# A change to a kernel

A Trainium2 kernel in Tile. Each change is traced through the code before it is run; then its result is given, and at the end why.

## The inputs

From the reference program:

~~~python
D_MODEL = 1024
BATCH = 1
SEQ = 256
DEPTH = 2
RWKV_HEADS = 8
RWKV_HEAD_DIM = 64
RWKV_WIDTH = RWKV_HEADS * RWKV_HEAD_DIM
DECAY_LORA = 64
AAA_LORA = 64
GATE_LORA = 128
RWKV_GN_EPS = 64e-5
RWKV_COLS = 3 * RWKV_WIDTH + DECAY_LORA + AAA_LORA + GATE_LORA
CONF_WIDTH = 256
CONF_CONV_WIDTH = 31
CONF_COLS = 2 * CONF_WIDTH
SHORT_WIDTH = 256
SHORT_CONV_WIDTH = 3
SHORT_COLS = 3 * SHORT_WIDTH
N_BRANCHES = 3
GATE_COLS = N_BRANCHES * D_MODEL
IN_COLS = RWKV_COLS + CONF_COLS + SHORT_COLS + GATE_COLS
D_FF = 2816
N_EXPERTS = 8
TOP_K = 2
EXPERT_FF = 2816
MOE_BLOCK = 256
LN_EPS = 1e-5
kernel_name = "hybrid_rwkv7_conformer_shortconv_moe_deepnorm"
~~~

The reference program's inputs, by name, type and shape:

~~~text
x: float32 [1, 256, 1024]
w_in: float32 [2, 1024, 6144]
rwkv_mu: float32 [2, 1792]
rwkv_w0: float32 [2, 512]
rwkv_w2: float32 [2, 64, 512]
rwkv_a0: float32 [2, 512]
rwkv_a2: float32 [2, 64, 512]
rwkv_g2: float32 [2, 128, 512]
rwkv_k_k: float32 [2, 512]
rwkv_k_a: float32 [2, 512]
rwkv_r_k: float32 [2, 8, 64]
rwkv_ln_g: float32 [2, 512]
rwkv_ln_b: float32 [2, 512]
rwkv_w_o: float32 [2, 512, 1024]
conf_dw: float32 [2, 31, 256]
conf_dw_b: float32 [2, 256]
conf_ln_g: float32 [2, 256]
conf_ln_b: float32 [2, 256]
conf_w_o: float32 [2, 256, 1024]
short_dw: float32 [2, 3, 256]
short_w_o: float32 [2, 256, 1024]
w_out: float32 [2, 1024, 1024]
ln1_g: float32 [2, 1024]
ln1_b: float32 [2, 1024]
ffn_w_gate: float32 [1, 1024, 2816]
ffn_w_up: float32 [1, 1024, 2816]
ffn_w_down: float32 [1, 2816, 1024]
moe_router: float32 [1, 1024, 8]
moe_w_gate: float32 [1, 8, 1024, 2816]
moe_w_up: float32 [1, 8, 1024, 2816]
moe_w_down: float32 [1, 8, 2816, 1024]
ln2_g: float32 [2, 1024]
ln2_b: float32 [2, 1024]
~~~

## The kernel

This version passes the check below. Parts that the changes do not touch are left out, as marked.

~~~python
import math
from contextlib import ExitStack
import numpy as np
import concourse.bass as bass
import concourse.bacc as bacc
import concourse.tile as tile
from concourse import mybir
from concourse.bass_utils import run_bass_kernel_spmd
F32 = mybir.dt.float32
F32R = mybir.dt.float32r
U32 = mybir.dt.uint32
I32 = mybir.dt.int32
AF = mybir.ActivationFunctionType
OP = mybir.AluOpType
AX = mybir.AxisListType
PSUM = bass.MemoryType.PSUM
D = 1024
T = 256
DEPTH = 2
NH = 8
CH = 4
FF = 2816
NE = 8
NJ = FF // 256
ALPHA = (2.0 * DEPTH) ** 0.25
# ... lines 26 to 43 left out
def pack(inp):
# ... lines 45 to 91 left out
    wst = np.stack(units)
# ... lines 93 to 104 left out
    lnp = np.stack([np.stack([f[n + "_g"][l], f[n + "_b"][l]]) for l in range(DEPTH) for n in ("ln1", "ln2")])
    router = f["moe_router"][0].reshape(8, 128, NE).transpose(1, 0, 2)
    arr = {
        "xtok": x.reshape(2, 128, D),
        "xT": x.T.reshape(8, 128, T).transpose(1, 0, 2),
        "wst": wst, "par": par, "lora": lora, "lnp": lnp, "router": router,
    }
    return {k: np.ascontiguousarray(v) for k, v in arr.items()}
class Net:
    A_TAGS = ("a", "Pi", "QR", "XV", "r", "k", "kk", "v", "RH")
    def __init__(self, ctx, tc, A, out, dbg=None, stop=None):
        self.ctx, self.tc, self.nc, self.A, self.out = ctx, tc, tc.nc, A, out
        self.dbg, self.stop = dbg or {}, stop
        nc = tc.nc
        self.unit = 0
        self.cst = ctx.enter_context(tc.tile_pool(name="cst", bufs=1))
        self.act = ctx.enter_context(tc.tile_pool(name="act", bufs=1))
        self.ring = ctx.enter_context(tc.tile_pool(name="ring", bufs=RING))
        self.hl = ctx.enter_context(tc.tile_pool(name="hl", bufs=HL))
        self.psA = ctx.enter_context(tc.tile_pool(name="psA", bufs=3, space=PSUM))
        self.psB = ctx.enter_context(tc.tile_pool(name="psB", bufs=5, space=PSUM))
        self.rings = [(self.ring, RING)]
        self.hls = [(self.hl, HL)]
        self.nhl = 0
    def dump(self, name, ap):
        if name in self.dbg:
            self.nc.sync.dma_start(self.dbg[name], ap)
    def pa(self):
        return self.psA.tile([128, 512], F32, name="pa")
    def pb(self):
        return self.psB.tile([128, 512], F32, name="pb")
    def fetch(self):
        pool = self.pick(self.rings, self.unit)
        raw = pool.tile([128, 2048], F32, name="raw")
        self.nc.sync.dma_start(raw, self.A["wst"][self.unit])
        self.unit += 1
        return raw
# ... lines 142 to 147 left out
    def split(self, src):
        pool = self.pick(self.hls, self.nhl)
        self.nhl += 1
        hi = pool.tile([128, 1024], F32R, name="hi")
        self.nc.scalar.copy(hi, src)
        lo = pool.tile([128, 1024], F32R, name="lo")
        self.nc.vector.tensor_sub(lo, src, hi)
        return hi, lo
    def halves(self):
        raw = self.fetch()
        for h in range(2):
            yield self.split(raw[:, h * 1024:(h + 1) * 1024])
    def mm3(self, out, lh, ll, rh, rl, start, stop):
        mm = self.nc.tensor.matmul
        mm(out, lhsT=lh, rhs=rh, start=start, stop=False)
        mm(out, lhsT=lh, rhs=rl, start=False, stop=False)
        mm(out, lhsT=ll, rhs=rh, start=False, stop=stop)
    def stt(self, out, a, s, b, op0=OP.mult, op1=OP.add):
        self.nc.vector.scalar_tensor_tensor(out, a, s, b, op0=op0, op1=op1)
    def hilo(self, pool, src, shape, name, bufs=None):
        hi = pool.tile(shape, F32R, name=name + "h", bufs=bufs)
        lo = pool.tile(shape, F32R, name=name + "l", bufs=bufs)
        self.nc.scalar.copy(hi, src)
        self.nc.vector.tensor_sub(lo, src, hi)
        return hi, lo
    def constants(self):
        with self.tc.tile_pool(name="tmpc", bufs=1, side="right") as tp:
            self.constants_(tp)
    def constants_(self, tp):
        nc, cst, A = self.nc, self.cst, self.A
        jp = tp.tile([128, 128], I32, name="jp")
        nc.gpsimd.iota(jp, pattern=[[1, 128]], base=0, channel_multiplier=-1)
# ... lines 180 to 186 stand in the diff
        nc.gpsimd.iota(si, pattern=[[0, 1]], base=0, channel_multiplier=1)
        tf = tp.tile([128, 128], F32, name="tf")
        nc.vector.tensor_copy(tf, ti)
        pf = tp.tile([128, 1], F32, name="pf")
        nc.vector.tensor_copy(pf, si)
        half = tp.tile([128, 1], F32, name="half")
        nc.vector.tensor_scalar(half, pf, 64.0, None, op0=OP.is_ge)
        sf = tp.tile([128, 1], F32, name="sf")
        self.stt(sf, half, -64.0, pf)
        mask = cst.tile([128, 128], F32, name="mask")
        self.mask = mask
        nc.vector.tensor_scalar(mask[:, 0:64], tf[:, 0:64], sf, None, op0=OP.is_gt)
        nc.vector.tensor_scalar(mask[:, 64:128], tf[:, 0:64], sf, None, op0=OP.is_ge)
        sb = tp.tile([128, 1], F32, name="sb")
        ci = tp.tile([128, 1], I32, name="ci")
        nc.vector.tensor_single_scalar(ci, si, 4, op=OP.logical_shift_right)
        nc.vector.tensor_single_scalar(ci, ci, 3, op=OP.bitwise_and)
        nc.vector.tensor_copy(sb, ci)
        tb = tp.tile([128, 64], F32, name="tb")
        tbi = tp.tile([128, 64], I32, name="tbi")
        nc.gpsimd.iota(tbi, pattern=[[1, 4], [0, 16]], base=0, channel_multiplier=0)
        nc.vector.tensor_copy(tb, tbi)
        m1 = cst.tile([128, 64], F32, name="m1")
        m2 = cst.tile([128, 64], F32, name="m2")
        s2 = tp.tile([128, 1], F32, name="s2")
        t2 = tp.tile([128, 64], F32, name="t2")
        nc.vector.tensor_scalar(s2, sb, 2.0, None, op0=OP.is_ge)
        nc.vector.tensor_scalar(t2, tb, 2.0, None, op0=OP.is_ge)
        nc.vector.tensor_scalar(m2, t2, s2, None, op0=OP.is_gt)
        nc.vector.tensor_scalar(m1, tb, sb, None, op0=OP.is_gt)
        nc.vector.tensor_sub(m1, m1, m2)
        self.m1, self.m2 = m1, m2
        self.od = cst.tile([128, 1], F32, name="od")
        nc.vector.tensor_single_scalar(ci, si, 1, op=OP.bitwise_and)
        nc.vector.tensor_copy(self.od, ci)
        self.ev = cst.tile([128, 1], F32, name="ev")
        nc.vector.tensor_scalar(self.ev, self.od, -1.0, 1.0, op0=OP.mult, op1=OP.add)
        self.nev = cst.tile([128, 1], F32, name="nev")
        nc.vector.tensor_scalar(self.nev, self.ev, -1.0, None, op0=OP.mult)
        eyei = tp.tile([128, 256], I32, name="eyei")
        nc.gpsimd.iota(eyei, pattern=[[1, 16], [-1, 16]], base=0, channel_multiplier=0)
        self.eye = cst.tile([128, 16, 16], F32, name="eye")
        nc.vector.tensor_scalar(self.eye.rearrange("p a b -> p (a b)"), eyei, 0.0, None, op0=OP.is_equal)
        self.bd = cst.tile([128, 128], F32, name="bd")
# ... lines 231 to 233 left out
        self.bdm = cst.tile([128, 128], F32, name="bdm")
        nc.vector.tensor_scalar(self.bdm, self.bd, 1.0 / 64.0, None, op0=OP.mult)
        self.hs = cst.tile([128, 4, 8], F32, name="hs")
# ... lines 237 to 240 left out
        self.hsm = cst.tile([128, 4, 8], F32, name="hsm")
        nc.vector.tensor_scalar(self.hsm, self.hs, 1.0 / 64.0, None, op0=OP.mult)
        pt = self.pb()
        self.hsT = cst.tile([8, 4, 128], F32, name="hsT")
        for i in range(4):
            nc.tensor.transpose(pt[0:8, i * 128:(i + 1) * 128], self.hs[:, i, :], self.ident)
        nc.scalar.copy(self.hsT.rearrange("p a b -> p (a b)"), pt[0:8, :])
        self.onc = cst.tile([128, 128], F32, name="onc")
        nc.vector.memset(self.onc, 1.0 / 256.0)
        self.rst = cst.tile([128, 256], F32, name="rst")
        nc.vector.memset(self.rst, 1.0)
        nc.vector.memset(self.rst.rearrange("p (c t) -> p c t", t=64)[:, :, 0:1], 0.0)
        self.Sbd = [cst.tile([128, 4, 2, 64], F32, name=f"Sbd{i}") for i in range(2)]
        for t in self.Sbd:
            nc.vector.memset(t, 0.0)
        self.eps = cst.tile([128, 2], F32, name="eps")
        nc.vector.memset(self.eps[:, 0:1], LN_EPS)
        nc.vector.memset(self.eps[:, 1:2], GN_EPS)
        self.par = cst.tile([128, DEPTH, NPAR], F32, name="par")
# ... lines 260 to 267 left out
    def load_x(self):
        nc, A = self.nc, self.A
        with self.tc.tile_pool(name="xin", bufs=1) as xp:
            xf = xp.tile([128, 8, T], F32, name="xf")
            nc.scalar.dma_start(xf, A["xT"])
            self.xTh = self.act.tile([128, 8, T], F32R, name="xTh")
            self.xTl = self.act.tile([128, 8, T], F32R, name="xTl")
# ... lines 275 to 279 left out
        hi, lo = hl
# ... lines 281 to 284 left out
        ps = self.pa()
        for c, hl in enumerate(self.halves()):
            self.proj(ps[:, c * 256:(c + 1) * 256], hl)
        return ps
    def mixer(self, l):
        nc, tc = self.nc, self.tc
        W, WA_ = self.rwb, self.rw
        def t4(name, dt=F32, bufs=None):
            return (WA_ if name in self.A_TAGS else W).tile([128, 4, T], dt, name=name, bufs=bufs)
        lora = self.ring.tile([128, 2048], F32, name="raw")[:, 0:1024]
        nc.sync.dma_start(lora, self.A["lora"][l])
        dst = {"r": t4("r"), "k": t4("k"), "v": t4("v")}
# ... lines 297 to 299 left out
            t = W.tile([128, T], F32, name="sh", bufs=2)
# ... lines 301 to 306 left out
        Pi = t4("Pi")
        g = t4("g")
        def lora_part():
# ... lines 310 to 313 left out
            for i in range(0, 4, 2):
# ... lines 315 to 318 left out
                for j in range(2):
                    nc.scalar.activation(a[:, i + j], ps[:, j * T:(j + 1) * T], AF.Sigmoid,
                                         bias=self.p(l, "a0", i + j))
            for i in range(0, 4, 2):
# ... lines 323 to 326 left out
                for j in range(2):
                    nc.scalar.activation(sig[:, i + j], ps[:, j * T:(j + 1) * T], AF.Sigmoid,
                                         bias=self.p(l, "w0", i + j))
# ... lines 330 to 352 left out
        kk = t4("kk")
# ... lines 354 to 357 left out
        ps = self.pb()
# ... lines 359 to 363 left out
        QR = WA_.tile([128, 4, CH, 2, 64], F32, name="QR")
        BK = [W.tile([128, 4, 2, 64], F32, name="BK", bufs=5) for _ in range(CH)]
# ... lines 366 to 368 left out
            t = W.tile([128, T], F32, name="sh", bufs=2)
# ... lines 370 to 394 left out
        XV = WA_.tile([128, CH, NH, 64], F32, name="XV")
# ... lines 396 to 412 left out
        M = W.tile([128, 2, 2, NH, 128], F32, name="M")
# ... lines 414 to 423 left out
        for c in range(CH):
# ... lines 425 to 427 left out
            BKt.append(W.tile([128, NH, 64], F32, name="BK", bufs=5))
            nc.scalar.copy(BKt[c].rearrange("p h t -> p (h t)"), ps)
        self.dump(f"M{l}", M)
        y = WA_.tile([128, 16, 32], F32, name="kk")
        for q in range(4):
            par = 1 if q < 2 else 0
            src = M[32 * q:32 * q + 32, par].rearrange("p c h t -> p (c h) t")
            src = src[:, :, 32 * (q % 2):32 * (q % 2) + 32].rearrange("p s (b t) -> p t s b", b=2)
# ... lines 436 to 440 left out
        tmp = W.tile([128, 256], F32, name="tmpT")
# ... lines 442 to 446 left out
        TT = WA_.tile([128, 16, 64], F32, name="r")
# ... lines 448 to 450 left out
        for dstT, view in ((TT, "p t s -> p t s"), (TN, "p t s -> p s t")):
            E = WA_.tile([128, 16, 2, 16], F32, name="RH")
            src = Tm if dstT is TT else Tm.rearrange("p t s -> p s t")
# ... lines 454 to 477 left out
        U = W.tile([128, 16, 64], F32, name="tmp", bufs=2)
        for b, ps in enumerate(sysmm(LT[0], TN)):
# ... lines 480 to 486 left out
        U = W.tile([128, 16, 64], F32, name="tmp", bufs=2)
        for b, ps in enumerate(sysmm(LT[1], TN)):
# ... lines 489 to 496 left out
        for c in range(CH):
# ... lines 498 to 517 left out
            if c + 1 < CH:
# ... lines 519 to 524 left out
                pv = ps[:, 0:256].rearrange("p (a t) -> p a t", a=4)
# ... lines 526 to 556 left out
        ps = self.pb()
        for i in range(4):
            nc.tensor.matmul(ps[0:8, 0:T], lhsT=self.hsm[:, i], rhs=sq[:, i], start=i == 0, stop=i == 3)
        rs = W.tile([8, T], F32, name="d2")
# ... lines 561 to 581 left out
        self.xo = []
# ... lines 583 to 586 left out
    def fill(self, l):
        nc, tc = self.nc, self.tc
        self.ybc = self.act.tile([128, 8, T], F32, name="ybc")
        yc = self.act.tile([128, 8, T], F32, name="ga")
        with tc.tile_pool(name="fl", bufs=1) as W:
            u = W.tile([128, 2, T + 30], F32, name="u")
            nc.gpsimd.memset(u[:, :, 0:30], 0.0)
            for i, pair in enumerate(PROJ_B):
                ps = self.proj2()
                sg = W.tile([128, T], F32, name="sg", bufs=2)
# ... lines 597 to 601 left out
            for i, pair in enumerate(PROJ_C):
                ps = self.proj2()
                if i < 2:
                    sg = W.tile([128, T], F32, name="sg", bufs=2)
# ... lines 606 to 612 left out
            for n in range(8):
                ps = self.proj2()
                nc.scalar.activation(self.ybc[:, n], ps[:, 0:T], AF.Sigmoid)
                nc.scalar.activation(yc[:, n], ps[:, T:2 * T], AF.Sigmoid)
            self.ysh, self.ysl = self.hilo(W, sy, [128, 2, T], "ys")
            cv = W.tile([128, 2, T], F32, name="cv")
            for i in range(2):
                nc.vector.tensor_scalar(cv[:, i], u[:, i, 0:T], self.p(l, "dw", 31 * i), self.p(l, "dw_b", i),
                                        op0=OP.mult, op1=OP.add)
                for j in range(1, 31):
                    self.stt(cv[:, i], u[:, i, j:j + T], self.p(l, "dw", 31 * i + j), cv[:, i])
            ps = self.pa()
# ... lines 625 to 630 left out
            ps = self.pa()
            for i in range(2):
                nc.tensor.matmul(ps[:, 0:T], lhsT=self.onc, rhs=sq[:, i], start=i == 0, stop=i == 1)
            rs = W.tile([128, T], F32, name="sg", bufs=2)
            nc.scalar.activation(rs, ps[:, 0:T], AF.Sqrt, bias=self.eps[:, 0:1])
            nc.vector.reciprocal(rs, rs)
            for i in range(2):
                nc.vector.tensor_mul(cv[:, i], cv[:, i], rs)
                nc.vector.tensor_scalar(cv[:, i], cv[:, i], self.p(l, "cln_g", i), self.p(l, "cln_b", i),
                                        op0=OP.mult, op1=OP.add)
            nc.scalar.activation(sq, cv, AF.Sigmoid)
            nc.vector.tensor_mul(cv, cv, sq)
            self.dump(f"cv{l}", cv)
            self.ych, self.ycl = self.hilo(W, cv, [128, 2, T], "ys")
            for o, yh, yl in ((yc, self.ysh, self.ysl), (self.ybc, self.ych, self.ycl)):
                for hn, (hi, lo) in enumerate(self.halves()):
                    for n in range(0, 4, 2):
                        ps = self.pa()
                        for j in range(2):
                            for k in range(2):
                                s = slice(((n + j) * 2 + k) * 128, ((n + j) * 2 + k + 1) * 128)
                                self.mm3(ps[:, j * T:(j + 1) * T], hi[:, s], lo[:, s], yh[:, k], yl[:, k], k == 0, k == 1)
                        r = o[:, 4 * hn + n:4 * hn + n + 2].rearrange("p a t -> p (a t)")
                        nc.vector.tensor_mul(r, r, ps)
                        if o is self.ybc:
                            r2 = yc[:, 4 * hn + n:4 * hn + n + 2].rearrange("p a t -> p (a t)")
                            nc.vector.tensor_add(r, r, r2)
        self.ga = self.act.tile([128, 8, T], F32, name="ga")
        for n in range(4):
            ps = self.proj2()
            nc.scalar.activation(self.ga[:, 2 * n:2 * n + 2].rearrange("p a t -> p (a t)"), ps, AF.Sigmoid)
    def merge(self, l):
        nc = self.nc
        mh = self.rw.tile([128, 8, T], F32R, name="QR")
        ml = self.rw.tile([128, 8, T], F32R, name="XV")
        for g in range(2):
            raw = self.fetch()
            for hn in range(2):
                hi, lo = self.split(raw[:, hn * 1024:(hn + 1) * 1024])
                n = 4 * g + 2 * hn
                ps = self.pa()
                for j in range(2):
                    for k in range(4):
                        s = slice((j * 4 + k) * 128, (j * 4 + k + 1) * 128)
                        self.mm3(ps[:, j * T:(j + 1) * T], hi[:, s], lo[:, s], self.yah[:, k], self.yal[:, k],
                                 k == 0, k == 3)
                s = slice(n, n + 2)
                t = self.rw.tile([128, 2, T], F32, name="RH")
                nc.vector.tensor_mul(t, ps.rearrange("p (a t) -> p a t", a=2), self.ga[:, s])
                nc.vector.tensor_add(t, t, self.ybc[:, s])
                nc.scalar.copy(mh[:, s], t)
                nc.vector.tensor_sub(ml[:, s], t, mh[:, s])
        self.acc = [self.pb() for _ in range(4)]
        hl = []
        for u in range(4):
# ... lines 686 to 726 stand in the diff
                k = 4 * g + j
# ... lines 728 to 743 stand in the diff
            hl2 = W.tile([128, 2, T], F32R, name="hl2", bufs=3)
            for f in range(2):
                ps = self.proj2()
                sg = W.tile([128, T], F32, name="fs", bufs=2)
                nc.scalar.activation(sg, ps[:, 0:T], AF.Silu)
                nc.vector.tensor_mul(sg, sg, ps[:, T:2 * T])
                nc.scalar.copy(hh[:, f], sg)
                nc.vector.tensor_sub(hl2[:, f], sg, hh[:, f])
            todo.append((j, hh, hl2, list(self.halves())))
            if self.acc is None:
                self.acc = [self.pb() for _ in range(4)]
            if 1 <= j < NJ - 1:
# ... lines 756 to 846 stand in the diff
            for m in range(2):
                nc.tensor.transpose(ps[:, m * 128:(m + 1) * 128], oh[:, m, i * 128:(i + 1) * 128], self.identr)
            nc.scalar.copy(oht[:, i], ps[:, 0:T])
# ... lines 850 to 888 stand in the diff
                for u in range(2):
                    raw = self.fetch()
                    for h in range(2):
                        hi, lo = self.split(raw[:, h * 1024:(h + 1) * 1024])
                        for kk in range(2):
                            k = 4 * u + 2 * h + kk
                            s = slice(kk * 512, (kk + 1) * 512)
                            self.mm3(ps, got[0][e % 2][:, k], got[1][e % 2][:, k], hi[:, s], lo[:, s], k == 0, k == 7)
                sg = W.tile([128, 256], F32, name="fs", bufs=2)
# ... lines 898 to 904 stand in the diff
                    nc.tensor.transpose(pt[:, f * 128:(f + 1) * 128], sg[:, f * 128:(f + 1) * 128], self.ident)
                hh = W.tile([128, 2, 128], F32R, name="hh", bufs=2)
                hl2 = W.tile([128, 2, 128], F32R, name="hl2", bufs=2)
                pv = pt[:, 0:256].rearrange("p (a t) -> p a t", a=2)
                nc.scalar.copy(hh, pv)
# ... lines 910 to 986 stand in the diff
        self.load_x()
# ... lines 988 to 993 stand in the diff
                self.mixer(l)
            with tc.tile_pool(name=f"ring{l}", bufs=RING2, reuse_waits="tile") as R, \
# ... lines 996 to 1034 stand in the diff
    A, feed = {}, {}
    for k, v in arrays.items():
        feed[f"in_{k}"] = v
        A[k] = nc.dram_tensor(f"in_{k}", v.shape, mybir.dt.from_np(v.dtype), kind="ExternalInput").ap()
    out = nc.dram_tensor("out_0_dram", (2, 128, D), F32, kind="ExternalOutput").ap()
    with tile.TileContext(nc) as tc:
        with ExitStack() as ctx:
            Net(ctx, tc, A, out).run()
    r = run_bass_kernel_spmd(nc, [feed], core_ids=[0])
    return r.results[0]["out_0_dram"].reshape(1, T, D)
~~~

## The check

Each version is built for the chip and then run in the instruction-level simulator with its race detector on. The run must end, and the outputs must be finite and agree with the reference within bounds. A version can fail by a data race, a semaphore race, a deadlock, NaN or inf, wrong values, a read of memory that it has not written, or a refusal by the build. The simulator fills memory that was never written with NaN and refuses most reads of bytes that still belong to an earlier tile. Tile gives a tile its slot at its first write; tiles of one tag take their slots in the order in which the code first writes them, while other ready work may be reordered; a deadlock over slots is found when the kernel is built.

## Change 1, to the kernel above

~~~diff
--- before.py
+++ after.py
@@ -180,7 +180,7 @@
         self.ident = cst.tile([128, 128], F32, name="ident")
         nc.vector.tensor_scalar(self.ident, jp, 0.0, None, op0=OP.is_equal)
         self.upper = cst.tile([128, 128], F32, name="upper")
-        nc.vector.tensor_scalar(self.upper, jp, 0.0, None, op0=OP.is_gt)
+        nc.vector.tensor_scalar(self.upper, jp, 0.0, None, op0=OP.is_ge)
         ti = tp.tile([128, 128], I32, name="ti")
         nc.gpsimd.iota(ti, pattern=[[0, 2], [1, 64]], base=0, channel_multiplier=0)
         si = tp.tile([128, 1], I32, name="si")
@@ -686,41 +686,50 @@
             hl += list(self.halves())
             for k in (2 * u, 2 * u + 1):
                 self.out_mm(mh[:, k, 0:128], ml[:, k, 0:128], hl[k], 0, k, 7)
-        for k in range(8):
-            self.out_mm(mh[:, k, 128:256], ml[:, k, 128:256], hl[k], 1, k, 7)
-    def out_mm(self, lh, ll, hl, m, k, last):
         for n in range(2):
+            for k in range(8):
+                self.out_mm(mh[:, k, 128:256], ml[:, k, 128:256], hl[k], 1, k, 7, (n,))
+    def out_mm(self, lh, ll, hl, m, k, last, ns=(0, 1)):
+        for n in ns:
             s = slice(n * 512, (n + 1) * 512)
             self.mm3(self.acc[2 * m + n], lh, ll, hl[0][:, s], hl[1][:, s], k == 0, k == last)
     def ln_rows(self, idx, pool, names=("lnG", "lnB")):
         G = pool.tile([128, D], F32, name=names[0])
         B = pool.tile([128, D], F32, name=names[1])
-        for t, j in ((G, 0), (B, 1)):
-            row = self.A["lnp"][idx, j]
-            self.nc.gpsimd.dma_start(t, bass.AP(tensor=row.tensor, offset=row.offset, ap=[[0, 128], [1, D]]))
+        self.row_load(G, idx, 0)
+        self.row_load(B, idx, 1)
         return G, B
-    def norm(self, m, src, G, B, pool):
-        nc = self.nc
+    def row_load(self, t, idx, j):
+        row = self.A["lnp"][idx, j]
+        self.nc.gpsimd.dma_start(t, bass.AP(tensor=row.tensor, offset=row.offset, ap=[[0, 128], [1, D]]))
+    def norm(self, m, src, G, B):
+        nc, cst = self.nc, self.cst
         x = self.xt[m]
+        st = cst.tile([128, 2, 6], F32, name="st", bufs=2)
         for n in range(2):
             s = slice(n * 512, (n + 1) * 512)
-            self.stt(x[:, s], self.xo[m][:, s], ALPHA, src[n])
-        st = pool.tile([128, 2, 6], F32, name="st", bufs=2)
+            if src is not None:
+                self.stt(x[:, s], self.xo[m][:, s], ALPHA, src[n])
+            nc.vector.bn_stats(st[:, n], x[:, s])
+        mv = cst.tile([128, 2], F32, name="mv", bufs=2)
+        nc.vector.bn_aggr(mv, st)
+        rs = cst.tile([128, 1], F32, name="rs", bufs=2)
+        nc.scalar.activation(rs, mv[:, 1:2], AF.Sqrt, bias=self.eps[:, 0:1])
         for n in range(2):
-            nc.vector.bn_stats(st[:, n], x[:, n * 512:(n + 1) * 512])
-        mv = pool.tile([128, 2], F32, name="mv", bufs=2)
-        nc.vector.bn_aggr(mv, st)
-        rs = pool.tile([128, 1], F32, name="rs", bufs=2)
-        nc.scalar.activation(rs, mv[:, 1:2], AF.Sqrt, bias=self.eps[:, 0:1])
+            s = slice(n * 512, (n + 1) * 512)
+            self.stt(x[:, s], x[:, s], mv[:, 0:1], G[:, s], OP.subtract, OP.mult)
         nc.vector.reciprocal(rs, rs)
-        nc.vector.tensor_scalar(x, x, mv[:, 0:1], rs, op0=OP.subtract, op1=OP.mult)
-        nc.vector.tensor_mul(x, x, G)
-        nc.vector.tensor_add(x, x, B)
-    def to_T(self, m):
+        for n in range(2):
+            s = slice(n * 512, (n + 1) * 512)
+            self.stt(x[:, s], x[:, s], rs, B[:, s])
+    def to_T(self, m, dst=None):
         nc = self.nc
-        if m == 0:
-            self.xTh = self.act.tile([128, 8, T], F32R, name="xTh")
-            self.xTl = self.act.tile([128, 8, T], F32R, name="xTl")
+        if dst is None:
+            if m == 0:
+                self.xTh = self.act.tile([128, 8, T], F32R, name="xTh")
+                self.xTl = self.act.tile([128, 8, T], F32R, name="xTl")
+            c = slice(m * 128, (m + 1) * 128)
+            dst = self.xTh[:, :, c], self.xTl[:, :, c]
         for g in range(2):
             ps = self.pa()
             for j in range(4):
@@ -728,16 +737,15 @@
                 nc.tensor.transpose(ps[:, j * 128:(j + 1) * 128], self.xt[m][:, k * 128:(k + 1) * 128], self.ident)
             pv = ps.rearrange("p (a t) -> p a t", a=4)
             s = slice(4 * g, 4 * g + 4)
-            c = slice(m * 128, (m + 1) * 128)
-            nc.scalar.copy(self.xTh[:, s, c], pv)
-            nc.vector.tensor_sub(self.xTl[:, s, c], pv, self.xTh[:, s, c])
+            nc.scalar.copy(dst[0][:, s], pv)
+            nc.vector.tensor_sub(dst[1][:, s], pv, dst[0][:, s])
     def ffn(self, l, W):
         nc = self.nc
         self.acc = None
-        def down(m, j, hh, hl2, wd):
+        def down(m, j, hh, hl2, wd, ns=(0, 1)):
             for f in range(2):
                 s = slice(m * 128, (m + 1) * 128)
-                self.out_mm(hh[:, f, s], hl2[:, f, s], wd[f], m, 2 * j + f, 2 * NJ - 1)
+                self.out_mm(hh[:, f, s], hl2[:, f, s], wd[f], m, 2 * j + f, 2 * NJ - 1, ns)
         todo = []
         for j in range(NJ):
             hh = W.tile([128, 2, T], F32R, name="hh", bufs=3)
@@ -756,91 +764,102 @@
                 for m in range(2):
                     down(m, *todo[0])
                 todo.pop(0)
-        for m in range(2):
+        for t in todo:
+            down(0, *t)
+        for n in range(2):
             for t in todo:
-                down(m, *t)
-    def router(self, W):
-        nc = self.nc
-        tf = W.tile([128, 8, NE], F32, name="rt")
+                down(1, *t, (n,))
+    def route_consts(self):
+        nc, C = self.nc, self.cst
+        tf = C.tile([128, 8, NE], F32, name="rt")
         nc.gpsimd.dma_start(tf, self.A["router"])
-        rh, rl = self.hilo(W, tf, [128, 8, NE], "rt")
-        io8i = W.tile([128, NE], I32, name="io8i")
-        nc.gpsimd.iota(io8i, pattern=[[1, NE]], base=0, channel_multiplier=0)
-        io8 = W.tile([128, NE], F32, name="io8")
-        nc.vector.tensor_copy(io8, io8i)
-        sel = W.tile([128, 2, NE], F32, name="sel")
-        wt = self.wt = W.tile([128, 2, NE], F32, name="wt")
-        for m in range(2):
-            c = slice(m * 128, (m + 1) * 128)
-            ps = self.pa()
-            for k in range(8):
-                self.mm3(ps[:, 0:NE], self.xTh[:, k, c], self.xTl[:, k, c], rh[:, k], rl[:, k], k == 0, k == 7)
-            lg = W.tile([128, NE], F32, name="lg", bufs=2)
-            nc.vector.tensor_copy(lg, ps[:, 0:NE])
-            top = W.tile([128, 8], F32, name="top", bufs=2)
-            nc.vector.max(top, lg)
-            idx = W.tile([128, 8], U32, name="idx", bufs=2)
-            nc.vector.max_index(idx, top, lg)
-            xf = W.tile([128, 2], F32, name="idxf", bufs=2)
-            nc.vector.tensor_copy(xf, idx[:, 0:2])
-            ex = W.tile([128, 4], F32, name="ex", bufs=2)
-            nc.vector.tensor_scalar(ex[:, 0:2], top[:, 0:2], top[:, 0:1], None, op0=OP.subtract)
-            nc.scalar.activation(ex[:, 0:2], ex[:, 0:2], AF.Exp)
-            nc.vector.tensor_add(ex[:, 2:3], ex[:, 0:1], ex[:, 1:2])
-            nc.vector.reciprocal(ex[:, 2:3], ex[:, 2:3])
-            nc.vector.tensor_scalar(ex[:, 0:2], ex[:, 0:2], ex[:, 2:3], None, op0=OP.mult)
-            oh = W.tile([128, 2, NE], F32, name="oh", bufs=2)
-            for j in range(2):
-                nc.vector.tensor_scalar(oh[:, j], io8, xf[:, j:j + 1], None, op0=OP.is_equal)
-            nc.vector.tensor_add(sel[:, m], oh[:, 0], oh[:, 1])
-            nc.vector.tensor_scalar(wt[:, m], oh[:, 0], ex[:, 0:1], None, op0=OP.mult)
-            self.stt(wt[:, m], oh[:, 1], ex[:, 1:2], wt[:, m])
-        ones = W.tile([128, 128], F32, name="ones")
-        nc.vector.memset(ones, 1.0)
-        pos = self.pos = W.tile([128, 2, NE], F32, name="pos")
-        for m in range(2):
-            ps = self.pa()
-            if m:
-                nc.tensor.matmul(ps[:, 0:NE], lhsT=ones, rhs=sel[:, 0], start=True, stop=False)
-            nc.tensor.matmul(ps[:, 0:NE], lhsT=self.upper, rhs=sel[:, m], start=m == 0, stop=True)
-            nc.vector.tensor_scalar(pos[:, m], ps[:, 0:NE], 1.0, None, op0=OP.add)
-        nc.vector.tensor_mul(pos, pos, sel)
-        nc.vector.tensor_scalar(pos, pos, -1.0, None, op0=OP.add)
+        self.rt = C.tile([128, 8, 2, NE], F32R, name="rthl")
+        nc.scalar.copy(self.rt[:, :, 0], tf)
+        nc.vector.tensor_sub(self.rt[:, :, 1], tf, self.rt[:, :, 0])
+        it = C.tile([128, 128], I32, name="it")
+        nc.gpsimd.iota(it, pattern=[[1, 128]], base=0, channel_multiplier=0)
+        self.io8 = C.tile([128, NE], F32, name="io8")
+        nc.vector.tensor_copy(self.io8, it[:, 0:NE])
+        self.slot = C.tile([128, 128], F32, name="slot")
+        nc.vector.tensor_scalar(self.slot, it, 1.0, None, op0=OP.add)
+        self.ones = C.tile([128, 128], F32, name="ones")
+        nc.vector.memset(self.ones, 1.0)
+        self.identr = C.tile([128, 128], F32R, name="identr")
+        nc.vector.tensor_copy(self.identr, self.ident)
+        self.sel = C.tile([128, 2, NE], F32, name="sel")
+        self.pos = C.tile([128, 2, NE], F32, name="pos")
+        self.wt = C.tile([128, 2, NE], F32, name="wt")
+        self.top = C.tile([128, 2, 8], F32, name="top")
+        self.oh8 = C.tile([128, 2, 2, NE], F32, name="oh8")
+        self.lg = C.tile([128, 2, NE], F32, name="lg")
+        self.xkh = self.xkl = None
+    def route(self, m, xh, xl):
+        nc, C = self.nc, self.cst
+        ps = self.pa()
+        for k in range(8):
+            r = self.rt[:, k].rearrange("p a e -> p (a e)")
+            nc.tensor.matmul(ps[:, 0:2 * NE], lhsT=xh[:, k], rhs=r, start=k == 0, stop=False)
+            nc.tensor.matmul(ps[:, 0:2 * NE], lhsT=xl[:, k], rhs=r, start=False, stop=k == 7)
+        nc.vector.tensor_reduce(self.lg[:, m], ps[:, 0:2 * NE].rearrange("p (a e) -> p e a", a=2), axis=AX.X, op=OP.add)
+        nc.vector.max(self.top[:, m], self.lg[:, m])
+        idx = C.tile([128, 8], U32, name="idx", bufs=2)
+        nc.vector.max_index(idx, self.top[:, m], self.lg[:, m])
+        xf = C.tile([128, 2], F32, name="idxf", bufs=2)
+        nc.vector.tensor_copy(xf, idx[:, 0:2])
+        for j in range(2):
+            nc.vector.tensor_scalar(self.oh8[:, m, j], self.io8, xf[:, j:j + 1], None, op0=OP.is_equal)
+        nc.vector.tensor_add(self.sel[:, m], self.oh8[:, m, 0], self.oh8[:, m, 1])
+        ps = self.pa()
+        if m:
+            nc.tensor.matmul(ps[:, 0:NE], lhsT=self.ones, rhs=self.sel[:, 0], start=True, stop=False)
+        nc.tensor.matmul(ps[:, 0:NE], lhsT=self.upper, rhs=self.sel[:, m], start=m == 0, stop=True)
+        nc.vector.tensor_mul(self.pos[:, m], ps[:, 0:NE], self.sel[:, m])
+    def weights(self):
+        nc, C = self.nc, self.cst
         ps = self.pa()
         for m in range(2):
-            nc.tensor.matmul(ps[:, 0:NE], lhsT=ones, rhs=sel[:, m], start=m == 0, stop=m == 1)
-        most = W.tile([128, 1], F32, name="most")
+            nc.tensor.matmul(ps[:, 0:NE], lhsT=self.ones, rhs=self.sel[:, m], start=m == 0, stop=m == 1)
+        most = C.tile([128, 1], F32, name="most")
         nc.vector.tensor_reduce(most, ps[:, 0:NE], axis=AX.X, op=OP.max)
-        self.most = W.tile([128, 1], I32, name="mosti")
+        self.most = C.tile([128, 1], I32, name="mosti")
         nc.vector.tensor_copy(self.most, most)
-        slot = self.slot = W.tile([128, 128], F32, name="slot")
-        sli = W.tile([128, 128], I32, name="sli")
-        nc.gpsimd.iota(sli, pattern=[[1, 128]], base=0, channel_multiplier=0)
-        nc.vector.tensor_copy(slot, sli)
-        self.identr = W.tile([128, 128], F32R, name="identr")
-        nc.vector.tensor_copy(self.identr, self.ident)
-        self.dump("pos", pos)
-        self.dump("wt", wt)
+        ex = C.tile([128, 2, 2], F32, name="ex")
+        for m in range(2):
+            nc.vector.tensor_scalar(ex[:, m], self.top[:, m, 0:2], self.top[:, m, 0:1], None, op0=OP.subtract)
+        nc.scalar.activation(ex, ex, AF.Exp)
+        den = C.tile([128, 2], F32, name="den")
+        nc.vector.tensor_add(den, ex[:, :, 0], ex[:, :, 1])
+        nc.vector.reciprocal(den, den)
+        for m in range(2):
+            nc.vector.tensor_scalar(ex[:, m], ex[:, m], den[:, m:m + 1], None, op0=OP.mult)
+            nc.vector.tensor_scalar(self.wt[:, m], self.oh8[:, m, 0], ex[:, m, 0:1], None, op0=OP.mult)
+            self.stt(self.wt[:, m], self.oh8[:, m, 1], ex[:, m, 1:2], self.wt[:, m])
+        self.dump("pos", self.pos)
+        self.dump("wt", self.wt)
     def gather(self, es, W):
         nc = self.nc
         n = len(es)
         oh = W.tile([128, 2, n * 128], F32R, name="ohm", bufs=2)
-        for i, e in enumerate(es):
-            for m in range(2):
+        for m in range(2):
+            for i, e in enumerate(es):
                 nc.vector.tensor_scalar(oh[:, m, i * 128:(i + 1) * 128], self.slot, self.pos[:, m, e:e + 1], None,
                                         op0=OP.is_equal)
         xeh = [W.tile([128, 8, 128], F32R, name="xeh", bufs=3) for _ in es]
         xel = [W.tile([128, 8, 128], F32R, name="xel", bufs=3) for _ in es]
-        for k in range(8):
+        for kp in range(4):
             ps = self.pa()
-            for m in range(2):
+            for kk in range(2):
+                k = 2 * kp + kk
                 s = slice(k * 128, (k + 1) * 128)
-                nc.tensor.matmul(ps[:, 0:n * 128], lhsT=self.xkh[:, m, s], rhs=oh[:, m], start=m == 0, stop=False)
-                nc.tensor.matmul(ps[:, 0:n * 128], lhsT=self.xkl[:, m, s], rhs=oh[:, m], start=False, stop=m == 1)
+                o = ps[:, kk * 256:kk * 256 + n * 128]
+                for m in range(2):
+                    nc.tensor.matmul(o, lhsT=self.xkh[:, m, s], rhs=oh[:, m], start=m == 0, stop=False)
+                    nc.tensor.matmul(o, lhsT=self.xkl[:, m, s], rhs=oh[:, m], start=False, stop=m == 1)
+            pv = ps.rearrange("p (k i t) -> p k i t", k=2, t=128)
             for i in range(n):
-                r = ps[:, i * 128:(i + 1) * 128]
-                nc.scalar.copy(xeh[i][:, k], r)
-                nc.vector.tensor_sub(xel[i][:, k], r, xeh[i][:, k])
+                q = slice(2 * kp, 2 * kp + 2)
+                nc.scalar.copy(xeh[i][:, q], pv[:, :, i])
+                nc.vector.tensor_sub(xel[i][:, q], pv[:, :, i], xeh[i][:, q])
         oht = W.tile([128, n, T], F32R, name="oht", bufs=2)
         for i in range(n):
             ps = self.psA.tile([128, 512], F32R, name="pa")
@@ -850,39 +869,38 @@
         return xeh, xel, oht
     def moe(self, W):
         nc = self.nc
-        self.xkh = self.act.tile([128, 2, D], F32R, name="xTh")
-        self.xkl = self.act.tile([128, 2, D], F32R, name="xTl")
-        for m in range(2):
-            nc.scalar.copy(self.xkh[:, m], self.xt[m])
-            nc.vector.tensor_sub(self.xkl[:, m], self.xt[m], self.xkh[:, m])
-        acc = self.act.tile([128, 2, D], F32, name="ybc")
-        nc.gpsimd.memset(acc, 0.0)
-        self.macc = acc
+        acc = self.macc
         got = None
         pend = None
-        def down(j, hh, hl2, wd, Y):
+        def down(j, hh, hl2, wd, Y, ns=(0, 1)):
             for f in range(2):
-                for n in range(2):
+                for n in ns:
                     s = slice(n * 512, (n + 1) * 512)
                     self.mm3(Y[n], hh[:, f], hl2[:, f], wd[f][0][:, s], wd[f][1][:, s], j == 0 and f == 0,
                              j == NJ - 1 and f == 1)
-        def scatter(e, Y, oht):
-            yh = W.tile([128, D], F32R, name="yh", bufs=1)
-            yl = W.tile([128, D], F32R, name="yl", bufs=1)
-            for n in range(2):
+        def scatter(e, Y, oht, ns=(0, 1)):
+            for n in ns:
                 s = slice(n * 512, (n + 1) * 512)
-                nc.scalar.copy(yh[:, s], Y[n])
-                nc.vector.tensor_sub(yl[:, s], Y[n], yh[:, s])
-            for m in range(2):
-                for n in range(2):
-                    s = slice(n * 512, (n + 1) * 512)
+                yh = W.tile([128, 512], F32R, name="yh", bufs=2)
+                yl = W.tile([128, 512], F32R, name="yl", bufs=2)
+                nc.scalar.copy(yh, Y[n])
+                nc.vector.tensor_sub(yl, Y[n], yh)
+                for m in range(2):
                     ps = self.pb()
-                    nc.tensor.matmul(ps, lhsT=oht[:, m * 128:(m + 1) * 128], rhs=yh[:, s], start=True, stop=False)
-                    nc.tensor.matmul(ps, lhsT=oht[:, m * 128:(m + 1) * 128], rhs=yl[:, s], start=False, stop=True)
+                    nc.tensor.matmul(ps, lhsT=oht[:, m * 128:(m + 1) * 128], rhs=yh, start=True, stop=False)
+                    nc.tensor.matmul(ps, lhsT=oht[:, m * 128:(m + 1) * 128], rhs=yl, start=False, stop=True)
                     self.stt(acc[:, m, s], ps, self.wt[:, m, e:e + 1], acc[:, m, s])
         for e in range(NE):
             if e % 2 == 0:
                 got = self.gather((e, e + 1), W)
+            if e == 0:
+                self.weights()
+                for m in range(2):
+                    nc.scalar.mul(acc[:, m], self.xt[m], ALPHA)
+            if e == NE // 2:
+                pend()
+                pend = None
+                self.spill(W)
             Y = None
             for j in range(NJ):
                 ps = self.pa()
@@ -898,7 +916,8 @@
                 nc.scalar.activation(sg, ps[:, 0:256], AF.Silu)
                 nc.vector.tensor_mul(sg, sg, ps[:, 256:512])
                 wd = list(self.halves())
-                if pend is not None:
+                last = e == NE - 1 and j == NJ - 1
+                if pend is not None and not last:
                     pend()
                 pt = self.pb()
                 for f in range(2):
@@ -910,77 +929,74 @@
                 nc.vector.tensor_sub(hl2, pv, hh)
                 if Y is None:
                     Y = [self.pb(), self.pb()]
-                def pend(j=j, hh=hh, hl2=hl2, wd=wd, Y=Y, e=e, oht=got[2][:, e % 2]):
-                    down(j, hh, hl2, wd, Y)
+                before = pend
+                def pend(ns=(0, 1), j=j, hh=hh, hl2=hl2, wd=wd, Y=Y, e=e, oht=got[2][:, e % 2]):
+                    down(j, hh, hl2, wd, Y, ns)
                     if j == NJ - 1:
-                        scatter(e, Y, oht)
-        pend()
-    def spill(self):
-        nc, tc = self.nc, self.tc
+                        scatter(e, Y, oht, ns)
+        for n in range(2):
+            before((n,))
+            pend((n,))
+    def spill(self, W):
+        nc, tc, K = self.nc, self.tc, self.cst
         most = nc.values_load(self.most[0:1, 0:1], min_val=0, max_val=T)
-        base = self.unit - 3 * NJ * NE
+        base = self.unit - 3 * NJ * (NE // 2)
         wst = self.A["wst"]
+        pos = K.tile([128, 2, NE], F32, name="spos")
+        wt = K.tile([128, 2, NE], F32, name="swt")
+        tmp = K.tile([128, 2, NE - 1], F32, name="rot")
+        oh = W.tile([128, 2, 128], F32R, name="ohm", bufs=2)
+        xe = W.tile([128, 8, 128], F32, name="xeh", bufs=3)
+        oht = W.tile([128, T], F32, name="oht", bufs=2)
+        ya = W.tile([128, D], F32, name="xel", bufs=3)
+        raw = [W.tile([128, D], F32, name=n, bufs=3) for n in ("xeh", "xeh", "xel", "xel")]
+        sg = W.tile([128, 256], F32, name="fs", bufs=2)
+        h = W.tile([128, 2, 128], F32, name="hh", bufs=2)
+        ps, pt = self.pa(), self.pb()
+        pr = self.psA.tile([128, 512], F32R, name="pa")
         with tc.If(most > 128):
-            with tc.tile_pool(name="sp", bufs=1) as W:
-                pos = W.tile([128, 2, NE], F32, name="pos")
-                wt = W.tile([128, 2, NE], F32, name="wt")
-                nc.vector.tensor_scalar(pos, self.pos, -128.0, None, op0=OP.add)
-                nc.vector.tensor_copy(wt, self.wt)
-                with tc.For_i(0, NE, 1) as e:
-                    oh = W.tile([128, 2, 128], F32, name="oh")
-                    xe = W.tile([128, 8, 128], F32, name="xe")
-                    oht = W.tile([128, T], F32, name="oht")
-                    ya = W.tile([128, D], F32, name="ya")
-                    nc.vector.memset(ya, 0.0)
+            nc.vector.tensor_scalar(pos, self.pos, -128.0, None, op0=OP.add)
+            nc.vector.tensor_copy(wt, self.wt)
+            with tc.For_i(0, NE, 1) as e:
+                nc.vector.memset(ya, 0.0)
+                for m in range(2):
+                    nc.vector.tensor_scalar(oh[:, m], self.slot, pos[:, m, 0:1], None, op0=OP.is_equal)
+                for k in range(8):
                     for m in range(2):
-                        nc.vector.tensor_scalar(oh[:, m], self.slot, pos[:, m, 0:1], None, op0=OP.is_equal)
-                    for k in range(8):
-                        ps = self.pa()
-                        for m in range(2):
-                            nc.tensor.matmul(ps[:, 0:128], lhsT=self.xo[m][:, k * 128:(k + 1) * 128], rhs=oh[:, m],
-                                             start=m == 0, stop=m == 1)
-                        nc.scalar.copy(xe[:, k], ps[:, 0:128])
-                    ps = self.pa()
-                    for m in range(2):
-                        nc.tensor.transpose(ps[:, m * 128:(m + 1) * 128], oh[:, m], self.ident)
-                    nc.scalar.copy(oht, ps[:, 0:T])
-                    for j in range(NJ):
-                        ps = self.pa()
-                        raw = []
-                        for u in range(3):
-                            r = W.tile([128, 2048], F32, name="sraw", bufs=3)
-                            src = wst[bass.ds(e * (3 * NJ) + (base + 3 * j + u), 1)]
-                            nc.sync.dma_start(r, src.rearrange("a p c -> p (a c)"))
-                            raw.append(r)
-                        for k in range(8):
-                            u, kk = divmod(k, 4)
-                            nc.tensor.matmul(ps, lhsT=xe[:, k], rhs=raw[u][:, kk * 512:(kk + 1) * 512],
-                                             start=k == 0, stop=k == 7)
-                        sg = W.tile([128, 256], F32, name="sfs")
-                        nc.scalar.activation(sg, ps[:, 0:256], AF.Silu)
-                        nc.vector.tensor_mul(sg, sg, ps[:, 256:512])
-                        pt = self.pb()
+                        s = slice(k * 128, (k + 1) * 128)
+                        nc.tensor.matmul(ps[:, 0:128], lhsT=self.xkh[:, m, s], rhs=oh[:, m], start=m == 0, stop=False)
+                        nc.tensor.matmul(ps[:, 0:128], lhsT=self.xkl[:, m, s], rhs=oh[:, m], start=False, stop=m == 1)
+                    nc.scalar.copy(xe[:, k], ps[:, 0:128])
+                for m in range(2):
+                    nc.tensor.transpose(pr[:, m * 128:(m + 1) * 128], oh[:, m], self.identr)
+                nc.scalar.copy(oht, pr[:, 0:T])
+                for j in range(NJ):
+                    for u in range(6):
+                        src = wst[bass.ds(e * (3 * NJ) + (base + 3 * j + u // 2), 1)]
+                        w = raw[u % 4]
+                        nc.sync.dma_start(w, src[:, :, u % 2 * D:(u % 2 + 1) * D].rearrange("a p c -> p (a c)"))
+                        if u < 4:
+                            for kk in range(2):
+                                nc.tensor.matmul(ps, lhsT=xe[:, 2 * u + kk], rhs=w[:, kk * 512:(kk + 1) * 512],
+                                                 start=u + kk == 0, stop=u + kk == 4)
+                    nc.scalar.activation(sg, ps[:, 0:256], AF.Silu)
+                    nc.vector.tensor_mul(sg, sg, ps[:, 256:512])
+                    for f in range(2):
+                        nc.tensor.transpose(pt[:, f * 128:(f + 1) * 128], sg[:, f * 128:(f + 1) * 128], self.ident)
+                    nc.scalar.copy(h.rearrange("p f t -> p (f t)"), pt[:, 0:256])
+                    for n in range(2):
                         for f in range(2):
-                            nc.tensor.transpose(pt[:, f * 128:(f + 1) * 128], sg[:, f * 128:(f + 1) * 128], self.ident)
-                        h = W.tile([128, 2, 128], F32, name="sh")
-                        nc.scalar.copy(h.rearrange("p f t -> p (f t)"), pt[:, 0:256])
-                        for n in range(2):
-                            pt = self.pb()
-                            for f in range(2):
-                                nc.tensor.matmul(pt, lhsT=h[:, f],
-                                                 rhs=raw[2][:, f * 1024 + n * 512:f * 1024 + (n + 1) * 512],
-                                                 start=f == 0, stop=f == 1)
-                            nc.vector.tensor_add(ya[:, n * 512:(n + 1) * 512], pt, ya[:, n * 512:(n + 1) * 512])
-                    for m in range(2):
-                        for n in range(2):
-                            s = slice(n * 512, (n + 1) * 512)
-                            ps = self.pb()
-                            nc.tensor.matmul(ps, lhsT=oht[:, m * 128:(m + 1) * 128], rhs=ya[:, s], start=True, stop=True)
-                            self.stt(self.macc[:, m, s], ps, wt[:, m, 0:1], self.macc[:, m, s])
-                    for t in (pos, wt):
-                        tmp = W.tile([128, 2, NE - 1], F32, name="rot")
-                        nc.vector.tensor_copy(tmp, t[:, :, 1:NE])
-                        nc.vector.tensor_copy(t[:, :, 0:NE - 1], tmp)
+                            nc.tensor.matmul(pt, lhsT=h[:, f], rhs=raw[f][:, n * 512:(n + 1) * 512],
+                                             start=f == 0, stop=f == 1)
+                        nc.vector.tensor_add(ya[:, n * 512:(n + 1) * 512], pt, ya[:, n * 512:(n + 1) * 512])
+                for m in range(2):
+                    for n in range(2):
+                        s = slice(n * 512, (n + 1) * 512)
+                        nc.tensor.matmul(pt, lhsT=oht[:, m * 128:(m + 1) * 128], rhs=ya[:, s], start=True, stop=True)
+                        self.stt(self.macc[:, m, s], pt, wt[:, m, 0:1], self.macc[:, m, s])
+                for t in (pos, wt):
+                    nc.vector.tensor_copy(tmp, t[:, :, 1:NE])
+                    nc.vector.tensor_copy(t[:, :, 0:NE - 1], tmp)
     def run(self):
         nc, tc = self.nc, self.tc
         self.constants()
@@ -988,6 +1004,7 @@
         dram = self.ctx.enter_context(tc.tile_pool(name="dram", bufs=1, space=bass.MemoryType.DRAM))
         self.xsave = dram.tile([2, 128, D], F32, name="xsave")
         for l in range(DEPTH):
+            moe = l % 2
             rw = ExitStack()
             self.rw = W = rw.enter_context(tc.tile_pool(name=f"rw{l}", bufs=1, side="right", reuse_waits="tile"))
             with tc.tile_pool(name=f"rwb{l}", bufs=1, reuse_waits="tile") as self.rwb:
@@ -996,39 +1013,52 @@
                     tc.tile_pool(name=f"hl{l}", bufs=HL2, reuse_waits="tile") as H:
                 self.rings.append((R, RING2))
                 self.hls.append((H, HL2))
+                if moe:
+                    self.route_consts()
                 self.merge(l)
                 G, B = self.ln_rows(2 * l, W, ("kk", "v"))
                 x = self.act.tile([128, 2, D], F32, name="ga")
                 self.xt = [x[:, m] for m in range(2)]
+                if moe:
+                    self.macc = self.act.tile([128, 2, D], F32, name="ybc")
+                    kh, kl = [self.act.tile([128, 2, D], F32R, name=n) for n in ("xTh", "xTl")]
                 for m in range(2):
-                    self.norm(m, [self.acc[2 * m], self.acc[2 * m + 1]], G, B, W)
-                    self.to_T(m)
+                    self.norm(m, [self.acc[2 * m], self.acc[2 * m + 1]], G, B)
+                    if not moe:
+                        self.to_T(m)
+                    else:
+                        xT = [W.tile([128, 8, 128], F32R, name=n) for n in (("a", "Pi"), ("r", "k"))[m]]
+                        self.to_T(m, xT)
+                        nc.scalar.copy(kh[:, m], self.xt[m])
+                        nc.vector.tensor_sub(kl[:, m], self.xt[m], kh[:, m])
+                        self.route(m, *xT)
                 self.dump(f"x1{l}0", self.xt[0])
                 rw.close()
                 self.xo = self.xt
-                K = self.ctx.enter_context(tc.tile_pool(name="keep", bufs=1, side="right", reuse_waits="tile")) if l % 2 else None
                 with tc.tile_pool(name=f"ffn{l}", bufs=1, side="right", reuse_waits="tile") as W:
-                    if l % 2 == 0:
+                    if not moe:
+                        G, B = self.ln_rows(2 * l + 1, W)
                         self.ffn(l, W)
                         src = [[self.acc[2 * m], self.acc[2 * m + 1]] for m in range(2)]
+                        for m in range(2):
+                            self.norm(m, src[m], G, B)
+                            self.to_T(m)
+                            nc.gpsimd.dma_start(self.xsave[m], self.xt[m])
                     else:
-                        self.router(K)
+                        self.xkh, self.xkl = kh, kl
                         self.moe(W)
-                        src = [[self.macc[:, m, 0:512], self.macc[:, m, 512:1024]] for m in range(2)]
+                        gb = self.act.tile([128, 2, D], F32, name="ga")
+                        self.row_load(gb[:, 0], 2 * l + 1, 0)
+                        self.row_load(gb[:, 1], 2 * l + 1, 1)
+                        self.xt = [self.macc[:, m] for m in range(2)]
+                        for m in range(2):
+                            self.norm(m, None, gb[:, 0], gb[:, 1])
+                            for n, q in enumerate((nc.sync, nc.scalar)):
+                                s = slice(n * 512, (n + 1) * 512)
+                                q.dma_start(self.out[m][:, s], self.xt[m][:, s])
+                    self.dump(f"x2{l}0", self.xt[0])
                 self.rings.pop()
                 self.hls.pop()
-            if l % 2:
-                self.spill()
-            with tc.tile_pool(name=f"ln{l}", bufs=1, side="right", reuse_waits="tile") as W:
-                G, B = self.ln_rows(2 * l + 1, W)
-                for m in range(2):
-                    self.norm(m, src[m], G, B, W)
-                    if l + 1 < DEPTH:
-                        self.to_T(m)
-                        nc.gpsimd.dma_start(self.xsave[m], self.xt[m])
-                    else:
-                        nc.sync.dma_start(self.out[m], self.xt[m])
-                self.dump(f"x2{l}0", self.xt[0])
 def kernel(**inputs):
     arrays = pack(inputs)
     nc = bacc.Bacc("TRN2", target_bir_lowering=False, num_devices=1)
~~~

### Trace

1. Hunks in order.
- `upper`: `is_gt` becomes `is_ge`.
- `merge`/`out_mm`: m=1 groups run n-outer; `norm` moves `st`, `mv`, `rs` to `cst`; `to_T` takes `dst`.
- `ffn`: the tail `down(1, ...)` is split by n.
- `router` becomes `route_consts`, `route`, `weights`; `slot` is 1-based; `gather` packs two k per `pa` bank.
- `moe`: `macc` seeded with `ALPHA*xt`; `spill(W)` called at e=4; last two `pend` split by n; `yh`, `yl` are [128,512], bufs=2.
- `spill`: all tiles declared before `tc.If`, on `cst` tags `spos`, `swt`, `rot`, on `W` tags `ohm`, `xeh`, `oht`, `xel`, `fs`, `hh`, plus `pa` twice and `pb`.
- `run`: `kh`, `kl` on tags `xTh`, `xTl`; `gb` on tag `ga`; output DMA in halves.

2. Do positions still match slots? `jp` = column − partition, so `upper[p,j]`=1 for j≥p, and the matmul gives an inclusive count. Times `sel`, it is 1..count for chosen tokens and 0 otherwise. `slot` = `it`+1 = 1..128, so 0 matches nothing. In `spill`, `pos`−128 maps 129 to slot 1. The numbering agrees.

3. `route`: rhs is [128,16] = hi|lo of the router. The sum over k of xh and xl against both halves, then `tensor_reduce` over `a`, gives (xh+xl)(rh+rl). Both matmul operands are F32R; the reduce has one PSUM input. `sel[:,0]` is written in `route(0)` before `route(1)` reads it. `wt` and `most` come from `weights()` at e=0, ahead of the first `scatter` and of `spill`.

4. `norm`: (x−mean)·G, then ·rs+B, equals the old formula. With `src=None`, x is `macc[:, m]`, seeded by `nc.scalar.mul(acc[:, m], self.xt[m], ALPHA)` at e=0; the old `memset` and the old ALPHA step are both replaced by it. `gb` takes the `ga` slot of `x`, whose last reads are that `mul`, so the slot frees. `kh` takes `xTh`'s slot; `route` reads the separate `xT` tiles instead, and `mixer`'s and `fill`'s projections were the earlier readers.

5. Does a second `start` in one bank spoil a group? In `gather`, kk=0 writes columns 0:256, and kk=1 starts on 256:512 only after kk=0's four matmuls. The Trainium skill, page PSUM — Partial Sum Buffer, states that a first matmul clears bits, not data, and that matmuls complete in program order; kk=0's sums stay readable. `acc[2]` and `acc[3]` are separate `pb` tiles, each with `k == 0` as start; in `ffn`, `todo` = j=9,10 at the end, stop at k=21.

6. Tail of `moe`: at e=7, j=10 `pend()` is skipped, `before` is j=9. Order is down9(0), down10(0), scatter(0), down9(1), down10(1), scatter(1). `hh`, `hl2` have bufs=2 and two are live. `wd` of j=9 and j=10 make four hi/lo pairs, plus the gate splits of j=10 made while j=9's are held; `merge` holds eight halves, so the pools suffice. `pb`: Y two, `pt` one, scatter two, within 5.

7. `spill` arithmetic. At e=4, `self.unit` has advanced 4·33 units, so `base` is the first expert's unit. u=0..3 feed k=2u+kk; `u + kk == 0` is the first and `u + kk == 4` only (3,1), the last. u=4,5 reload `raw[0]`, `raw[1]` with the down halves, read as `raw[f]`. The indices hold.

8. Which slots does `spill` need at e=4? `got = self.gather((e, e + 1), W)` runs first, since 4 % 2 == 0. It writes `xeh[0]`, `xeh[1]` (tag `xeh`, bufs=3) and `xel[0]`, `xel[1]` (tag `xel`, bufs=3). Their readers are `self.mm3(ps, got[0][e % 2][:, k], got[1][e % 2][:, k], ...)` for e=4 and e=5, traced after `self.spill(W)` returns. Two of three slots in each tag stay held across the `If`.

9. `spill` declares `xe`, `raw[0]`, `raw[1]` on `xeh` and `ya`, `raw[2]`, `raw[3]` on `xel`: three per tag. All sizes are 4096 bytes per partition, so size is no issue. Can they pass through the one free slot in turn? `nc.tensor.matmul(ps, lhsT=xe[:, 2 * u + kk], rhs=w[...])` at u=0 reads `xe` and `raw[0]` in one instruction, both `xeh`. `ya` is written by `memset` at the loop top and read by the last matmul, while `raw[2]` is written at u=2. Each tag needs at least two free slots and has one.

10. Can experts 4 and 5 run first and free the gather's slots? The `If` is scheduled as one block with nothing interleaved, so either they all precede it or all follow it. Suppose they precede. Their loop writes `sg` (tag `fs`), `hh` (tag `hh`) and `ps` (tag `pa`), and `spill`'s `sg`, `h`, `ps` of those tags are written earlier in the code. Tiles of one tag are first written in code order, so expert 4's first `pa` tile cannot be written before `spill`'s `ps`. That order is barred. Suppose they follow. Then `xe` takes the third `xeh` slot, and `nc.sync.dma_start(w, ...)` for `raw[0]` waits for a slot that only expert 4's matmuls release; these wait for the block. Can gather(4,5) be delayed past the block instead? Its `xeh` tiles are written before `xe` in code order, so no. The cycle is closed.

11. Does the runtime condition rescue it? With 512 assignments over 8 experts, `most > 128` is likely false, but slots are given at build, whatever branch runs. The old `spill` used a pool `sp` of its own after all experts; that separation went with the removed block.

12. Remaining tags in `spill`: `ohm` bufs=2, gather's `oh` is finished before; `oht` bufs=2, after `pend()` only gather(4,5)'s is live, one free; `pa` 2 of 3, `pb` 1 of 5; `fs`, `hh` free after `pend()`. The new `oh` lives across the loop in one slot. Whether the builder accepts tiles declared outside an `If` and written inside `For_i`, or F32 and F32R tiles on one tag, the Trainium skill does not say. The SBUF total cannot be formed, since `RING`, `HL` are left out; `cst` grows by about 3 KiB.

13. Weighing. Steps 2 to 7 close. Steps 8 to 10 give a slot cycle on `xeh`, and again on `xel`, that is certain on every schedule and independent of data; it would be found when the kernel is built. A refusal for space or for the declarations of step 12 is only possible and ranks below. The forecast is a deadlock.

Verdict before the run: it deadlocks (chance of passing: 7 in 100).

### Result

The version deadlocked.

~~~text
DeadlockException: Deadlock detected!
Tile xel_11518 (needed by I-11528, BassTileConditionalBlock from kernel.py::957) is waiting for a slot of tag 'xel' (without tag= or offset=, a tile's tag is its name) of pool 'ffn1' (bufs=3); only 2 of that tag's slots are held (by xel_11399, xel_11400), but this control-flow block can't start until as many are free as its body uses.
Tile hi_11978 (needed by I-11979, InstTensorCopy from kernel.py::152) is waiting for a slot of tag 'hi' (without tag= or offset=, a tile's tag is its name) of pool 'hl1' (bufs=6); all of that tag's slots are held by hi_11879, hi_11926, hi_11930, hi_11946, hi_11956, hi_11968.
Tile hi_11993 (needed by I-11994, InstTensorCopy from kernel.py::152) is waiting for a slot of tag 'hi' (without tag= or offset=, a tile's tag is its name) of pool 'hl' (bufs=3); all of that tag's slots are held by hi_11889, hi_11901, hi_11911.
Tile raw_12098 (needed by I-12099, InstDMACopy from kernel.py::139) is waiting for a slot of tag 'raw' (without tag= or offset=, a tile's tag is its name) of pool 'ring1' (bufs=2); all of that tag's slots are held by raw_11966, raw_11991.
Tile raw_12145 (needed by I-12146, InstDMACopy from kernel.py::139) is waiting for a slot of tag 'raw' (without tag= or offset=, a tile's tag is its name) of pool 'ring' (bufs=3); all of that tag's slots are held by raw_12021, raw_12043, raw_12068.
If the tiles on a line above must be live at the same time, raise bufs= for their tag or give some of them another tag.
  line 1070, in kernel: with tile.TileContext(nc) as tc:
~~~

## Trying a fix

Step 8 found this, with steps 9 and 10: `xel_11399` and `xel_11400` are the gather's two `xel` tiles, and `xel_11518` is one of the three the block at line 957 needs from bufs=3. The `hi` and `raw` lines follow from it. The spill must precede that gather.

~~~diff
--- before.py
+++ after.py
@@ -892,4 +892,8 @@
                     self.stt(acc[:, m, s], ps, self.wt[:, m, e:e + 1], acc[:, m, s])
         for e in range(NE):
+            if e == NE // 2:
+                pend()
+                pend = None
+                self.spill(W)
             if e % 2 == 0:
                 got = self.gather((e, e + 1), W)
@@ -898,8 +902,4 @@
                 for m in range(2):
                     nc.scalar.mul(acc[:, m], self.xt[m], ALPHA)
-            if e == NE // 2:
-                pend()
-                pend = None
-                self.spill(W)
             Y = None
             for j in range(NJ):
~~~

After `pend()`, no tile of gather(2,3) has a later reader, so all three slots of `xeh` and of `xel` can become free for the block. Gather(4,5) then follows it. `gather` fetches no unit, so `base` is unchanged, and no space is added. The rest of the change has not yet run: a fault in the `If` body, in the split tail or in the values could still show. Those parts traced clean, so a pass is likelier. Chance of passing: 79 in 100.

The patched version passed the check.

The run confirms that the failing order of calls was the fault; the patched version was not run on a chip. The patch cures the fault: `gather((4, 5))` now writes after the block. It gives up only the freedom of that gather to be ordered beside the end of expert 3, and keeps `spill` in the middle of `moe` on borrowed tags. That the spill "must precede that gather" is too strong: the message also names a larger `bufs=` or another tag, and neither was tried. No run shows the body of the `If` taken, and no hunk was tested alone.

## Why change 1 failed

The deciding rule comes from the message: a control-flow block cannot start until as many slots of a tag are free as its body uses for tiles that hold none yet. The body uses 3 and 3 − 2 = 1 was free. Before the change the spill's body had its own pool and was traced after every expert, so no gather's tile was waiting for a reader behind it.

On a chip. The build stops while the instructions are being ordered, so no program exists and nothing reaches a chip.

The trace in hindsight. Steps 8 to 10 decided it: two of three `xel` slots held across the `If`. Step 9's "at least two free slots" holds as a lower bound; the block demands as many as its body uses, three. Step 10 reaches the right cycle but is wrong in its mechanism: `xe` does not take the third `xeh` slot with `raw[0]` waiting inside the block, since the block does not start at all. Its choice that the experts "all precede it or all follow it" is also too narrow, since their fetches and splits likely ran ahead of the block while their matmuls waited.

The `xeh` cycle that step 10 followed has the same count, is not printed, and goes with the same move. Step 12's "about 3 KiB" is low: the tiles added to `cst` sum to 3712 bytes per partition before padding, about 3.6 KiB.

The patched version settles step 12's doubts at build: space, declarations outside `tc.If`, and mixed F32 and F32R on one tag are accepted. Step 7's indices count as not run.

To carry over. When a `tc.If` body is made to borrow tags from the surrounding pool, count for each tag the slots that the body uses, plus one for each other tile written before the block whose last reader must follow it; the sum must not exceed `bufs`.
